# A change to a kernel

A Trainium2 kernel in raw Bass. Each change is traced through the code before it is run; then its result is given, and at the end why.

## The inputs

From the reference program:

~~~python
D_MODEL = 2048
BATCH = 1
SEQ = 256
DEPTH = 1
POOL_WINDOWS = (2, 4, 8, 16)
POOL_GROUPS = 4
POOL_WIDTH = D_MODEL // 2
POOL_GROUP_DIM = POOL_WIDTH // POOL_GROUPS
GLA_HEADS = 4
GLA_KEY_DIM = D_MODEL // 2
GLA_VALUE_DIM = D_MODEL
GLA_HEAD_K = GLA_KEY_DIM // GLA_HEADS
GLA_HEAD_V = GLA_VALUE_DIM // GLA_HEADS
GLA_GATE_RANK = 16
GLA_GATE_TAU = 16.0
GLA_CHUNK = 64
D_FF = -(-8 * D_MODEL // (3 * 256)) * 256
N_BRANCHES = 2
EPS = 1e-6
IN_SIZES = (POOL_WIDTH, GLA_KEY_DIM, GLA_KEY_DIM, GLA_VALUE_DIM, GLA_GATE_RANK, GLA_VALUE_DIM, N_BRANCHES * D_MODEL)
D_IN = sum(IN_SIZES)
DEPTH_2 = 2
MEM_TOKENS = 256
ROPE_THETA = 10000.0
Q_BLOCK = 128
MLA_HEADS = D_MODEL // 256
QK_NOPE_DIM = 128
QK_ROPE_DIM = 64
QK_HEAD_DIM = QK_NOPE_DIM + QK_ROPE_DIM
V_HEAD_DIM = 128
Q_LORA_RANK = D_MODEL // 4
KV_LORA_RANK = D_MODEL // 8
MLA_WIDTH = MLA_HEADS * V_HEAD_DIM
CONV_WIDTH = D_MODEL // 4
CONV_K = 3
MEM_HEADS = 4
MEM_HEAD_DIM = D_MODEL // 16
def setup_inputs(seed=0):
    out = dict(first_inputs(seed))
    for name, value in second_inputs(seed + 1).items():
        if name != "x":
            out[name + "_2"] = value
    return out
def setup_inputs(seed=0):
    import zlib
    import numpy as np
    out = dict(_drawn_inputs(seed))
    spreads = {}
    factors = {'b_branch_gates': 8.0,
     'q_norm_g_2': 8.0,
     'kv_norm_g_2': 8.0,
     'mem_norm_g_2': 8.0,
     'post_norm_g_2': 3.627}
    for name, (base, spread) in spreads.items():
        noise = np.random.default_rng([zlib.crc32(name.encode()), seed]).standard_normal(out[name].shape)
        drawn = base * np.exp(spread * noise) if base else spread * noise
        out[name] = __import__('jax').numpy.asarray(drawn.astype(out[name].dtype))
    for name, factor in factors.items():
        out[name] = (out[name] * factor).astype(out[name].dtype)
    return out
~~~

## The kernel

This version passes the check below. Parts that the changes do not touch are left out, as marked.

~~~python
from contextlib import ExitStack
import numpy as np
import concourse.bass as bass
from concourse import mybir
F32 = mybir.dt.float32
F32R = mybir.dt.float32r
I32 = mybir.dt.int32
ACT = mybir.ActivationFunctionType
ALU = mybir.AluOpType
AX = mybir.AxisListType
T = 256
DM = 2048
# ... lines 13 to 67 left out
def weight_groups(a):
# ... lines 69 to 109 left out
    for l in range(2):
# ... lines 111 to 115 left out
        def ukv(j):
            add(f"ukv{l}{j}", "kvT", w_kv, 512 * j, kts=range(2), ev=("d", 1))
# ... lines 118 to 126 left out
        ukv(0)
        gt(1)
        uq(2)
        ukv(1)
        gt(2)
        uq(3)
        ukv(2)
        add(f"gc{l}", "xT3", w_i, 1344, ev=("a", 2))
        ukv(3)
        add(f"xi{l}", "xT3", w_i, 1856)
        add(f"gb{l}_", "xT3", w_i, 832)
        for c in range(4):
            add(f"o{l}{c}", "yT", w_o, 512 * c, kts=KO, ev=("a" if (l, c) == (0, 3) else "d", 2))
# ... lines 140 to 144 left out
        self.first, self.end, self.evac, self.slabs, self.slab_at = {}, {}, {}, [], []
# ... lines 146 to 192 left out
ROUNDS = ((56, 60, 63, 69), (70, 74, 77, 81), (96, 100, 103, 107), (118, 122, 125, 129), (140, 144, 147, 151),
# ... lines 194 to 196 left out
SEMAPHORES = """mm hi lo ev_a ev_d nh sq st_r st_v rstd scl sq0 warm xsq xrd xss msq mrd mss hT_h hT_l pool_m wp_h wp_l dT_h dT paT_h paT_l gu g_h la_m la_d la_a zq zo d_zq d_zo
qk_c sc_m g_c sd sc_e e_m lev_m dg v_h at_d a_h av_m on_d oT_h oT_l sig mix_d mx_r mix_t mix_h mix_l mem_h mem_l rp rp_a xr xt_t
xt_h xt_l mk_t mk_c f_t f_h f_l fs_d sc mx ex rl pt_t pt_c pv ys yt_t y_h y_l ql_t ql_h ql_l kv_t kv_h kv_l kp_t kp_c qm_t
# ... lines 200 to 204 left out
    def wait_ge(self, sem, value):
        if self.seen.get(id(sem), 0) < value:
            self.seen[id(sem)] = value
            self.engine.wait_ge(sem, value)
class Memory:
    pass
def buffers(nc, ctx):
    m = Memory()
    base = 1152
    def at(name, shape, off, dt=F32):
        return nc.alloc_sbuf_tensor_at(name, shape, dt, offset=base + int(off * 1024))
# ... lines 216 to 219 left out
    m.pb = {i: ctx.enter_context(nc.psum_tensor(f"pb{i}", [128, 512], F32)) for i in (4, 5, 6, 7)}
# ... lines 221 to 277 left out
    m.facc = at("facc", [128, 2, DM], RC + 16)
    m.FST = [at(f"fst{i}", [128, 2, 512], RC + 32 + 4 * i) for i in range(2)]
    m.fT = [halves("fT0", 12, RA, RA + 12), halves("fT1", 12, RC + 40, RC + 52)]
    m.BC2 = at("BC2", [128, DM], RA + 24)
    m.xT3 = halves("xT3", 16, RB, RB + 16)
    m.turned = at("turned", [128, 4, T], 4.5)
    m.squares = [at("sqq", [128, 4, 4, 2, 32], 8), at("sqo", [128, 4, 4, 2, 32], 214.5)]
    m.across = at("across", [128, 4, 4, 2, 32], 218.5)
    m.yT = halves("yT", 16, RA, RA + 16)
    m.qlT = halves("qlT", 4, RA + 8, RA + 24)
    m.kvT = halves("kvT", 2, RA + 6, RA + 22)
    m.qT = [halves(f"qT{i}", 2, RC + 16 + 4 * i, RC + 18 + 4 * i) for i in range(2)]
    m.qTr = [halves(f"qTr{i}", 1, RC + 24 + 2 * i, RC + 25 + 2 * i) for i in range(2)]
    m.kT = [halves(f"kT{i}", 2, RC + 28 + 4 * i, RC + 30 + 4 * i) for i in range(2)]
    m.qmT = halves("qmT", 4, RC + 28, RC + 32)
    m.mkS = halves("mkS", 4, RC + 36, RC + 40)
    m.vt = at("vt", [128, 2, 8, 128], RC + 36)
    m.gates = [at(f"gt{i}", [128, 2, 512], RC + 44 + 4 * i) for i in range(4)]
# ... lines 296 to 301 stand in the diff
    m.rtmp = [at(f"rt{i}", [128, 2, 2, 32], 220 + 0.5 * i) for i in range(4)]
    m.cosT = at("cosT", [128, 2, 32], 222)
    m.sinT = at("sinT", [128, 2, 32], 222.25)
    m.invf = at("invf", [128, 32], 222.5)
    m.posi = at("posi", [128, 2], 222.625, I32)
    m.WO2 = at("WO2", [128, 2, DM], RC + 16)
    m.BC3 = at("BC3", [128, DM], RC + 36)
    m.uT = [at(f"uT{l}", [128, 4, T], 200 + 8 * l) for l in range(2)]
    m.cT = [at(f"cT{l}", [128, 4, T], 204 + 8 * l) for l in range(2)]
    m.acts = {"hT": m.hT, "paT": m.paT, "mixT": m.mixT, "memT": m.memT, "x2T": m.x2T, "fT0": m.fT[0], "fT1": m.fT[1],
              "xT3": m.xT3, "qlT": m.qlT, "kvT": m.kvT, "yT": m.yT}
    used = [0]
    def stat(n):
        used[0] += n
        return m.st[:, used[0] - n:used[0]]
    m.neg_half, m.pf, m.ones, m.first = stat(2), stat(2), stat(1), stat(1)
# ... lines 318 to 320 left out
    m.three = stat(2)
# ... lines 322 to 343 left out
def part(c):
    return slice(c * 512, (c + 1) * 512)
def piece(k):
    return next(i for i, (_, end) in enumerate(PIECES) if k < end)
def ready(p, act, k, layer):
    if act in ("hT", "x2T", "xT3"):
        n = {"hT": 0, "x2T": 0, "xT3": 16 * (layer + 1)}[act]
        return ("hT_l" if act == "hT" else "xt_l"), n + k + 1
    if act in ("paT", "oT"):
        return act + "_l", k + 1
    if act == "mixT":
        return "mix_l", k // 2 + 1
    if act in ("memT", "memA", "memB"):
        return "mem_l", k // 4 + 1 if act == "memT" else {"memA": 4, "memB": 20}[act] + k + 1
    if act in ("qlT", "kvT"):
        return act[:2] + "_l", (4 if act == "qlT" else 2) * layer + k + 1
# ... lines 360 to 366 stand in the diff
    x_in = a["x"].rearrange("b (h p) d -> p (b h) d", p=128)
    def load(j):
        g, kts, _ = p.slabs[j]
        r = m.raw[j % NRAW][:, 0:len(kts) * g.n].rearrange("p (k n) -> p k n", n=g.n)
        o = 0
        for ap, n in g.cols:
            if j >= NRAW:
                w.wait_ge(s["lo"], p.split[j - NRAW])
            e.dma_start(r[:, :, o:o + n], ap[kts[0] * 128:(kts[-1] + 1) * 128, :].rearrange("(k p) n -> p k n", p=128)
                        ).then_inc(s[f"raw{j % NRAW}"], 16)
            o += n
    def load_x(i):
        k = slice(*PIECES[i])
        e.dma_start(m.xT[:, k, :], a["xT"][:, k, :]).then_inc(s[f"d_t{i}"], 16)
    def spread(dst, src):
        e.dma_start(dst[:, :], src.broadcast_to([128, DM])).then_inc(s["d_bc"], 16)
    def memory_again(n):
        for c in range(4):
# ... lines 385 to 391 stand in the diff
                w.wait_ge(s["f_l"], 22)
            e.dma_start(m.memS[n][c % 2][:, :, :], a["memT"][:, 4 * c:4 * c + 4, :]).then_inc(s[f"d_m{c}"], 16)
    def across(src, sem, at0, waits):
        for a in range(4):
            for r in range(4):
                if r % 2 == 0:
                    yield at0 + 2 * a + r // 2
                for sm, value in waits:
                    w.wait_ge(s[sm], value)
                e.dma_start(m.across[32 * r:32 * r + 32, a, :, :, :], src[32 * a:32 * a + 32, r, :, :, :]
                            ).then_inc(s[sem], 16)
    def background():
        yield 9
        e.dma_start(m.poolM[:, :, :, :].rearrange("p a g t -> p (a g t)"), cpool).then_inc(s["d_pm"], 16)
        yield 13
        e.dma_start(m.wpool[:, :, :], a["w_pool"][0].rearrange("g (c p) d -> p (g c) d", p=128)).then_inc(s["d_wp"], 16)
# ... lines 408 to 433 left out
        w.wait_ge(s["mm"], p.end["ya3"])
# ... lines 435 to 441 left out
        for c in range(4):
            yield 483 + 3 * c
            w.wait_ge(s["mm"], p.end["yb3"])
# ... lines 445 to 450 left out
        w.wait_ge(s["mm"], p.end["mv0"])
        spread(m.BC2, a["norm_ffn_post"])
        yield from memory_again(0)
        for l in range(2):
            yield p.first[f"ql{l}"] + ROUNDS[5][2] + 2
# ... lines 456 to 521 left out
def tensor_program(nc, s, m, p):
# ... lines 523 to 525 left out
    bank = {}
    def free(b):
        if b in bank:
            w.wait_ge(s[bank[b][0]], bank[b][1])
    def turn(b, j, src):
        w.wait_ge(s["d_id"], 16)
        for half in range(2):
            o = j * T + half * 128
            ins = e.transpose(pb[b][:, o:o + 128], src[half], ident[:, :])
        return ins
    def turn_pair(b, src, f0):
        for j in range(2):
            ins = turn(b, j, [src[:, half, (f0 + j) * 128:(f0 + j + 1) * 128] for half in range(2)])
        return ins
    def row_sums(at0, src, sem, value, done, stat):
        yield at0
# ... lines 542 to 544 left out
        for half in range(2):
            ins = e.matmul(pb[5][:, half:half + 1], src[:, half * 128:half * 128 + 128], m.ones, start=True, stop=True)
        ins.then_inc(s[done], 1)
        bank[5] = ("st_v", RS[stat])
    def pool(c):
        for i in range(2):
# ... lines 551 to 555 left out
            for f in range(2):
# ... lines 557 to 559 left out
                ins = e.matmul(pb[4 + i][:, o + 128:o + T], late, win[:, 1, 128:T], start=False, stop=True,
                               skip_group_check=True)
            ins.then_inc(s["pool_m"], 1)
        for i in range(2):
# ... lines 564 to 567 left out
            for f in range(2):
                o, cols = pb[4 + i][:, f * T:(f + 1) * T], slice(f * 128, (f + 1) * 128)
                for h in range(2):
# ... lines 571 to 573 left out
                    ins = e.matmul(o, wh[:, cols], dl, start=False, stop=(h == 1))
            ins.then_inc(s["pool_m"], 1)
            bank[4 + i] = ("paT_l", 2 * j + 2)
    def decay():
        for i in range(4):
# ... lines 579 to 586 left out
            bank[b] = ("la_d", 3 * i + 1)
    def head(h):
        V, E = m.HV[h], m.E
        at0 = p.end[f"v{h}"]
        yield at0 + 2
# ... lines 592 to 594 left out
        for half in range(2):
            for ft in range(2):
                c0, o = h * 256 + ft * 128, half * 256 + ft * 128
                ins = e.matmul(pb[4][:, o:o + 128], m.la[:, half, c0:c0 + 128], m.cM[:, half * 128:half * 128 + 128],
                               start=True, stop=True)
        ins.then_inc(s["sc_m"], 1)
        bank[4] = ("g_c", 2 * h + 1)
        for i in range(2):
            yield at0 + 22 + i
            free(4 + i)
            w.wait_ge(s["e_m"], 16 * h + 16)
            for j in range(4):
                for ft in range(2):
                    ins = e.matmul(pb[4 + i][:, j * 128:j * 128 + 128], E[:, 4 * i + j, 0, ft, :], E[:, 4 * i + j, 1, ft, :],
                                   start=(ft == 0), stop=(ft == 1))
            ins.then_inc(s["lev_m"], 1)
            bank[4 + i] = ("at_d", 9 * h + 1 + 2 * i)
        yield at0 + 31
        w.wait_ge(s["at_d"], 9 * h + 9)
        w.wait_ge(s["ev_d"], p.evac[f"v{h}"])
        for half, of in ((0, ((0, 0),)), (1, ((2, 0), (1, 1)))):
            for i, (block, rows) in enumerate(of):
                for n, (x, y) in enumerate(((0, 0), (0, 1), (1, 0))):
                    ins = e.matmul(pb[4 + half][:, :], m.ATS[x][:, block, :], V[y][:, rows, :], start=(i == 0 and n == 0),
                                   stop=(block < 2 and n == 2))
            ins.then_inc(s["av_m"], 1)
        bank[4], bank[5] = ("on_d", 2 * h + 1), ("on_d", 2 * h + 2)
    def mix_turns():
        c = 3
        for i in range(2):
# ... lines 625 to 628 left out
            bank[6 + i] = ("mix_l", 2 * c + i + 1)
    def mk_turns(l):
        for i in range(2):
# ... lines 632 to 635 left out
            bank[6 + i] = ("mk_c", 2 * l + i + 1)
    def residual_turns(r, ats):
        for i in range(8):
# ... lines 639 to 643 left out
            bank[b] = ("xt_l", 16 * r + 2 * i + 2)
    def lat_turns(l, name, n, at0):
        S = m.S2[S2_OF[name]]
        for i in range(n):
            yield at0 + i
# ... lines 649 to 653 left out
            bank[6 + i] = (f"{name}_l", (l * n + i + 1) * 2)
    def attention(l, r, which):
        idx = 2 * (6 * l + r)
        if which == 0:
# ... lines 658 to 660 left out
            if r < 2:
# ... lines 662 to 664 left out
                for ln in range(2):
                    h = 2 * r + ln
                    for qh in range(2):
# ... lines 668 to 670 left out
                        ins = e.matmul(o, m.qmT[1][:, h, qs], m.mkS[0][:, h, :], start=False, stop=True)
                    ins.then_inc(s["sc"], 1)
            else:
# ... lines 674 to 676 left out
                w.wait_ge(s["ev_d"], p.evac[f"ukv{l}{r - 2}"])
                (qh_, ql_), (kh_, kl_) = m.qT[j], m.kT[j]
                for ln in range(2):
                    for qh in range(2):
# ... lines 681 to 685 left out
                        ins = e.matmul(o, m.qTr[j][ln][:, 0, qs], m.kpeT[1][:, 0, :], start=False, stop=True)
                    ins.then_inc(s["sc"], 1)
        if which == 1:
            for ln in range(2):
                free(6 + ln)
                w.wait_ge(s["ex"], 2 * (idx + ln) + 2)
                for kk in range(2):
                    ins = turn(6 + ln, kk, [m.P[ln][:, qh, kk * 128:kk * 128 + 128] for qh in range(2)])
                ins.then_inc(s["pt_t"], 1)
                bank[6 + ln] = ("pt_c", idx + ln + 1)
        if which == 2:
            for ln in range(2):
                h = 2 * r + ln if r < 2 else 2 * (r - 2) + ln
                w.wait_ge(s["pt_c"], idx + ln + 1)
                for qh in range(2):
                    for kk in range(2):
                        v = m.mv[l][:, kk, h * 128:h * 128 + 128] if r < 2 else m.vt[:, kk, h, :]
                        ins = e.matmul(pb[4 + ln][:, qh * 128:qh * 128 + 128], m.PT[ln][:, kk, qh * 128:qh * 128 + 128], v,
# ... lines 704 to 715 stand in the diff
        w.wait_ge(s["ev_a"], p.evac[f"uq{l}{j}"])
        for f in range(2):
            ins = turn(6, f, [S[:, half, f * 192:f * 192 + 128] for half in range(2)])
        ins.then_inc(s["uq_t"], 1)
        bank[6] = ("uq_l", 4 * l + j + 1)
    def uqr_turn(l, j):
        free(7)
        w.wait_ge(s["rp"], RP[f"uq{l}{j}"])
        turn(7, 0, [m.rope_o[:, half, :] for half in range(2)]).then_inc(s["uqr_t"], 1)
        bank[7] = ("uqr_l", 2 * (4 * l + j + 1))
    def layer(l):
        L = p.first[f"ql{l}"]
        yield from lat_turns(l, "ql", 2, L + 19)
        yield from lat_turns(l, "kv", 1, L + 39)
        yield L + 41
# ... lines 731 to 733 left out
        bank[7] = ("kp_l", l + 1)
        for i in range(2):
# ... lines 736 to 739 left out
            bank[6 + i] = ("qm_l", 2 * l + i + 1)
        for r in range(2):
            for which in range(4):
                yield L + ROUNDS[r][which]
                attention(l, r, which)
                if r == 1 and which == 0:
                    yield L + UQ_N[0]
                    uq_turn(l, 0)
                if r == 1 and which == 2:
# ... lines 749 to 754 left out
        for r in range(2, 6):
            for which in range(4):
                yield L + ROUNDS[r][which]
                attention(l, r, which)
# ... lines 759 to 764 left out
        for i in range(2):
# ... lines 766 to 769 left out
            bank[6 + i] = ("u_c", 2 * l + i + 1)
        for i in range(2):
# ... lines 772 to 775 left out
            bank[6 + i] = ("gbm", 2 * l + i + 1)
    def background():
# ... lines 778 to 787 left out
        for l in range(2):
# ... lines 789 to 791 left out
            yield from layer(l)
# ... lines 793 to 798 left out
    for i, g in enumerate(p.groups):
        acc = m.pm[i % 2]
        layer_of = int(g.name[2:3]) if g.act in ("xT3", "qlT", "kvT") and g.name[:2] != "uk" else 0
        if g.act in ("xT3", "qlT", "kvT", "yT"):
            layer_of = 1 if p.first[g.name] >= p.first["ql1"] else 0
        for k in g.kts:
# ... lines 805 to 816 left out
            elif g.act in ("fT0", "fT1"):
# ... lines 818 to 826 left out
            at0 = (n - p.slabs[j][2]) * g.n
            c = slice(at0, at0 + g.n)
            first, last = k == g.kts[0], k == g.kts[-1]
            if g.swap:
                o = acc[0:96, 0, 0:T]
                hs, ls = (x[:, 6 * at0:6 * at0 + 96] for x in (h, l))
                e.matmul(o, hs, ah[:, kk, :], start=first, stop=False)
                e.matmul(o, ls, ah[:, kk, :], start=False, stop=False)
                ins = e.matmul(o, hs, al[:, kk, :], start=False, stop=last)
            elif n == 0:
                for x, y, sem in ((ah, h, "hi"), (al, h, "hT_l"), (ah, l, "lo")):
                    w.wait_ge(s[sem], 1)
                    for half in range(2):
                        ins = e.matmul(acc[:, half, :], x[:, 0, half * 128:half * 128 + 128], y[:, c], start=(sem == "hi"),
                                       stop=False)
            elif g.name.startswith("ukv"):
                for b in range(2):
                    o, c = acc[:, 0, b * T:(b + 1) * T], slice(at0 + b * 128, at0 + b * 128 + 128)
# ... lines 845 to 847 left out
                c = slice(at0 + 256, at0 + 512)
                for half in range(2):
# ... lines 850 to 852 left out
                    ins = e.matmul(o, al[:, kk, t], h[:, c], start=False, stop=last, skip_group_check=True)
            else:
                for half in range(1 if g.name == LAST else 2):
# ... lines 856 to 859 left out
                    ins = e.matmul(o, al[:, kk, t], h[:, c], start=False, stop=last)
            if g.name != LAST:
                ins.then_inc(s["mm"], 1)
            elif last:
                ins.then_inc(s["half"], 1)
# ... lines 865 to 869 left out
    for i, k in enumerate(g.kts):
# ... lines 871 to 875 left out
        e.matmul(acc[:, 1, :], al[:, k, 128:T], h[:, c], start=False, stop=(k == g.kts[-1])).then_inc(s["mm"], 1)
def scalar_program(nc, s, m, xT, lead, p):
# ... lines 878 to 885 left out
    e.activation(m.first, m.ones, ACT.Copy).then_inc(s["sq0"], 1)
# ... lines 887 to 894 left out
    def view(b, n=2):
        return m.pb[b][:, 0:n * T].rearrange("p (n t) -> p n t", t=T)
    def heads_copied(h):
# ... lines 898 to 900 left out
        e.activation(m.HQ[h][:, :, :, :].rearrange("p h f (a t) -> p f h a t", a=4),
                     m.across[:, :, 0:2, :, :].rearrange("p a f h t -> p f h a t"), ACT.Copy).then_inc(s["qk_c"], 1)
        for half in range(2):
            e.activation(m.HK[h][:, 1 - half, :, :].rearrange("p f (a t) -> p f a t", a=4),
                         m.across[:, :, 2:4, half, :].rearrange("p a f t -> p f a t"), ACT.Copy).then_inc(s["qk_c"], 1)
    def high_across(h):
        for k in range(4):
            w.wait_ge(s["d_zo"], 256 * h + 256)
            e.activation(m.oT[h][0][:, k, :].rearrange("p (h a t) -> p h a t", h=2, a=4),
                         m.across[:, :, k, :, :].rearrange("p a h t -> p h a t"), ACT.Copy, scale=m.gcol("gla", k)
                         ).then_inc(s["oT_h"], 1)
    def high_gain(b, dst, k0, gname, g0, sem):
        w.wait_ge(s["d_gain"], 16)
        for j in range(2):
            e.activation(dst[:, k0 + j, :], view(b)[:, j, :], ACT.Copy, scale=m.gcol(gname, g0 + j)).then_inc(s[sem], 1)
    def taken(i, name, dst, func=ACT.Copy, scale=None, n=512):
        acc = m.pm[p.groups.index(p.g[name]) % 2]
        w.wait_ge(s["mm"], p.end[name])
        for half in range(2):
            e.activation(dst[:, half, 0:n], acc[:, half, 0:n], func, scale=m.rs[scale][:, half:half + 1]
                         ).then_inc(s["ev_a"], 1)
    def out_squares(name, key, c):
        acc = m.pm[p.groups.index(p.g[name]) % 2]
        w.wait_ge(s["mm"], p.end[name])
        for half in range(2):
            squares(acc[:, half, :], m.ssq[key][:, half * 4 + c:half * 4 + c + 1])
    def out_last(name, dst):
        acc = m.pm[p.groups.index(p.g[name]) % 2]
        for half in range(2):
            e.activation(dst[:, half, part(3)], acc[:, half, :], ACT.Copy).then_inc(s["ev_a"], 1)
    def attention(l, r, which):
        idx = 2 * (6 * l + r)
        if which == 0:
            for ln in range(2):
                nb, ls = m.lane[ln][1], m.lane[ln][2]
# ... lines 936 to 952 stand in the diff
                  "uq3": ("uq_t", 4 * l + 3)}[key]
        roped = {"uq0": f"kv{l}", "uq1": f"kv{l}", "uq2": f"uq{l}1", "uq3": f"uq{l}2"}[key]
        w.wait_ge(s["rstd"], RS[f"ql{l}"])
        w.wait_ge(s[before[0]], before[1])
        w.wait_ge(s["rp"], RP[roped])
        taken(0, f"uq{l}{j}", m.S2[S2_OF[key]], scale=f"ql{l}", n=384)
    def uq_copy(l, j):
        w.wait_ge(s["uq_t"], 4 * l + j + 1)
        if j >= 2:
            w.wait_ge(s["sc"], 12 * l + 2 * j + 2)
        e.activation(m.qT[j % 2][0][:, :, :], view(6), ACT.Copy).then_inc(s["uq_c"], 1)
    def uqr_copy(l, j):
        w.wait_ge(s["uqr_t"], 4 * l + j + 1)
        if j >= 2:
            w.wait_ge(s["sc"], 12 * l + 2 * j + 2)
        for ln in range(2):
            rows = slice(64 * ln, 64 * ln + 64)
            e.activation(m.qTr[j % 2][ln][rows, 0, :], m.pb[7][rows, 0:T], ACT.Copy).then_inc(s["uqr_c"], 1)
    def ukv_taken(l, j):
        name = f"ukv{l}{j}"
        acc = m.pm[p.groups.index(p.g[name]) % 2]
        w.wait_ge(s["mm"], p.end[name])
# ... lines 975 to 978 left out
        e.activation(m.vt[:, :, 2 * j:2 * j + 2, :], acc[:, 1, :].rearrange("p (a h d) -> p a h d", a=2, h=2), ACT.Copy
                     ).then_inc(s["uk_c"], 1)
        e.activation(m.kT[j % 2][0][:, :, :], acc[:, 0, :].rearrange("p (n t) -> p n t", n=2), ACT.Copy
                     ).then_inc(s["uk_c"], 1)
    def gate_taken(l, g):
        w.wait_ge(s["rstd"], RS[f"r{l + 1}"])
        if l:
            w.wait_ge(s["ys"], 24)
# ... lines 987 to 989 left out
    def memory_high(n, c):
        yield p.first[MEM_FROM[n]] + MEM_SPLITS[n][c]
        if n:
            w.wait_ge(s["ys"], 24)
            w.wait_ge(s["gb_t"], 2)
        else:
            w.wait_ge(s["mm"], p.end["d23"])
        w.wait_ge(s[f"d_m{c}"], 32 + 16 * n)
        for k in range(4):
            e.activation((m.memA, m.memB)[n][c // 2][0][:, c % 2 * 4 + k, :], m.memS[n][c % 2][:, k, :], ACT.Copy,
                         scale=m.gcol("mem1", 4 * c + k)).then_inc(s["mem_h"], 1)
    def residual_high(r, i, b, gname, over):
        w.wait_ge(s["xt_t"], 8 * r + i + 1)
        w.wait_ge(s["mm"], p.end[over])
# ... lines 1004 to 1008 left out
    def layer(l):
        L = p.first[f"ql{l}"]
# ... lines 1011 to 1019 left out
        if l:
            for i in range(2):
# ... lines 1022 to 1024 left out
                e.activation(m.mkT[1][:, 2 * i:2 * i + 2, :], view(6 + i), ACT.Copy).then_inc(s["mk_c"], 1)
# ... lines 1026 to 1046 left out
        for half in range(2):
            e.activation(m.S2[1][:, half, 0:256], m.S2[1][:, half, 0:256], ACT.Copy, scale=m.rs[f"kv{l}"][:, half:half + 1]
# ... lines 1049 to 1053 left out
        e.activation(m.mkS[0][:, :, :], m.mkT[l][:, :, :], ACT.Copy).then_inc(s["mk_h"], 1)
        yield L + 42
        w.wait_ge(s["kp_t"], l + 1)
        if l:
            w.wait_ge(s["pv"], 12)
        e.activation(m.kpeT[0][:, :, :], view(7, 1), ACT.Copy).then_inc(s["kp_c"], 1)
        yield p.end[f"qm{l}"]
        w.wait_ge(s["ql_t"], 2 * l + 2)
        w.wait_ge(s["sq"], SQ[f"ql{l}"])
        taken(0, f"qm{l}", m.S2[0], scale=f"r{r}")
        for i in range(2):
            yield L + 51 + 2 * i
            w.wait_ge(s["qm_t"], 2 * l + i + 1)
            e.activation(m.qmT[0][:, 2 * i:2 * i + 2, :], view(6 + i), ACT.Copy).then_inc(s["qm_c"], 1)
        yield L + ROUNDS[0][0] + 2
        attention(l, 0, 0)
        yield p.end[f"gt{l}3"]
# ... lines 1071 to 1084 stand in the diff
        yield p.end[f"uq{l}1"]
        uq_taken(l, 1)
        yield p.end[f"ukv{l}0"]
        ukv_taken(l, 0)
        yield L + UQ_N[1] + 1
        uq_copy(l, 1)
        yield L + UQ_R[1] + 1
        uqr_copy(l, 1)
        for rr in range(2, 6):
            yield L + ROUNDS[rr][0] + 2
            attention(l, rr, 0)
            if rr < 4:
                yield p.end[f"gt{l}{rr - 1}"]
                gate_taken(l, rr - 1)
            if rr == 4:
                yield p.end[f"gc{l}"]
# ... lines 1101 to 1107 stand in the diff
                uq_taken(l, rr)
            if rr < 5:
                yield p.end[f"ukv{l}{rr - 1}"]
                ukv_taken(l, rr - 1)
            if rr < 4:
                yield L + UQ_N[rr] + 1
                uq_copy(l, rr)
            if rr < 4:
                yield L + UQ_R[rr] + 1
                uqr_copy(l, rr)
        for i in range(2):
            yield L + 172 + 2 * i
            w.wait_ge(s["u_t"], 2 * l + i + 1)
            w.wait_ge(s["pv"], 12 * l + 4)
            e.activation(m.uT[l][:, 2 * i:2 * i + 2, :], view(6 + i), ACT.Copy).then_inc(s["u_c"], 1)
        for i in range(2):
            yield L + 187 + i
            w.wait_ge(s["mm"], p.end[f"uq{l}3"])
            w.wait_ge(s["gbm"], 2 * l + i + 1)
            e.activation(m.yT[0][:, 8 + 2 * i:10 + 2 * i, :], m.cT[l][:, 2 * i:2 * i + 2, :], ACT.Copy
# ... lines 1128 to 1138 left out
        else:
# ... lines 1140 to 1142 left out
            w.wait_ge(s["mm"], p.end[LAST])
            squares(acc[:, 1, :], m.ssq["lay1"][:, 7:8])
    def background():
        for k in range(16):
            yield k - 1 if k < 2 else k // 2
            w.wait_ge(s[f"d_t{piece(k)}"], 16)
            e.activation(m.hT[0][:, k, :], m.xT[:, k, :], ACT.Copy, scale=m.lead[:, k:k + 1]).then_inc(s["hT_h"], 1)
# ... lines 1150 to 1152 left out
        def pooled(c):
            for i in range(2):
# ... lines 1155 to 1157 left out
                e.activation(m.dT[0][:, ft0:ft0 + 2, :], view(4 + i), ACT.Copy).then_inc(s["dT_h"], 1)
# ... lines 1159 to 1162 left out
        for i in range(2):
# ... lines 1164 to 1166 left out
            e.activation(m.wpS[0][:, 4 * i:4 * i + 4, :], m.wpool[:, 4 * i:4 * i + 4, :], ACT.Copy).then_inc(s["wp_h"], 1)
# ... lines 1168 to 1175 left out
        e.activation(m.wguS[:, :], m.wgu[:, :], ACT.Copy).then_inc(s["gu"], 1)
        yield p.end["g"]
        w.wait_ge(s["mm"], p.end["g"])
        e.activation(m.glrT[:, :], m.pm[0][0:96, 0, 0:T], ACT.Copy).then_inc(s["g_h"], 1)
# ... lines 1180 to 1184 left out
        for h in range(4):
# ... lines 1186 to 1197 left out
            w.wait_ge(s["mm"], p.end[f"v{h}"])
            for half in range(2):
                e.activation(m.HV[h][0][:, half, :], acc[:, half, :], ACT.Copy, scale=m.rs["x"][:, half:half + 1]
# ... lines 1201 to 1206 left out
            e.activation(m.G[:, 0:2, :, :], G, ACT.Copy).then_inc(s["g_c"], 1)
            w.wait_ge(s["g_c"], 2 * h + 1)
            e.activation(m.G[:, 2, :, :], m.G[:, 0, :, :], ACT.Copy).then_inc(s["g_c"], 1)
# ... lines 1210 to 1228 left out
            e.activation(m.ATS[0][:, :, :], m.AT[:, :, :], ACT.Copy).then_inc(s["a_h"], 1)
# ... lines 1230 to 1233 left out
        for c in range(4):
# ... lines 1235 to 1242 left out
            for i in range(2):
# ... lines 1244 to 1249 left out
                e.activation(m.mixT[0][:, 4 * c + 2 * i:4 * c + 2 * i + 2, :],
                             view(6 + i) if c == 3 else m.turned[:, 2 * i:2 * i + 2, :], ACT.Copy).then_inc(s["mix_h"], 1)
# ... lines 1252 to 1258 left out
        for c in range(4):
            yield 500 + 2 * c
            w.wait_ge(s["mm"], p.end["gb3"])
            w.wait_ge(s[f"d_m{c}"], 16)
            e.activation(m.memT[0][:, 4 * c:4 * c + 4, :], m.memR[c][:, :, :], ACT.Copy).then_inc(s["mem_h"], 1)
# ... lines 1264 to 1276 left out
        for i in range(2):
            yield p.end["mk0"] + 3 + 2 * i
            w.wait_ge(s["mk_t"], i + 1)
            e.activation(m.mkT[0][:, 2 * i:2 * i + 2, :], view(6 + i), ACT.Copy).then_inc(s["mk_c"], 1)
# ... lines 1281 to 1285 left out
        for q, (c0, n) in enumerate(PARTS):
            for c in range(c0, c0 + n):
# ... lines 1288 to 1292 left out
                for i in range(2):
                    yield p.end[f"fu{c}"] + 10 + i
                    k = 4 * (c - c0) + 2 * i
                    w.wait_ge(s["mm"], p.end["mv0"] if q < 2 else p.end[f"d{q - 2}3"])
                    w.wait_ge(s["sq"], SQ["r0"])
                    w.wait_ge(s["f_t"], c + 1)
                    e.activation(m.fT[q % 2][0][:, k:k + 2, :], m.turned[:, 2 * i:2 * i + 2, :], ACT.Copy
                                 ).then_inc(s["f_h"], 1)
            if q == 1:
                for c in range(4):
                    yield p.end[f"d0{c}"]
                    acc = m.pm[p.groups.index(p.g[f"d0{c}"]) % 2]
                    w.wait_ge(s["mm"], p.end[f"d0{c}"])
                    w.wait_ge(s["xr"], 8)
                    e.activation(m.facc[:, :, part(c)], acc[:, :, :], ACT.Copy).then_inc(s["ev_a"], 1)
# ... lines 1308 to 1313 left out
        for l in range(2):
            yield from layer(l)
# ... lines 1316 to 1318 left out
    for j, (g, kts, _) in enumerate(p.slabs):
# ... lines 1320 to 1325 left out
        if p.slot[j] >= NSPLIT:
            w.wait_ge(s["mm"], p.end["gb1_"])
        elif j >= NSPLIT:
            w.wait_ge(s["mm"], p.slab_end(j - NSPLIT))
        if g.swap:
            e.activation(six(h, len(kts)), once(r, len(kts)), ACT.Copy).then_inc(s["hi"], 1)
        elif g.gain is None:
            n = len(kts) * g.n
            e.activation(h[:, 0:n], r[:, 0:n], ACT.Copy).then_inc(s["hi"], 1)
        else:
            for i, k in enumerate(kts):
                c = slice(i * g.n, (i + 1) * g.n)
                e.activation(h[:, c], r[:, c], ACT.Copy, scale=m.gcol(g.gain, k)).then_inc(s["hi"], 1)
    while due <= p.steps:
        due = next(bg, p.steps + 1)
def vector_program(nc, s, m, p):
# ... lines 1342 to 1344 left out
    def view(b, n=2):
        return m.pb[b][:, 0:n * T].rearrange("p (n t) -> p n t", t=T)
    def turn(src, at0, sem, written, value):
        yield at0
        w.wait_ge(s[written], value)
        for row in range(4):
            of = src[32 * row:32 * row + 32, :, :].rearrange("p h (k r c) -> p h k r c", r=4, c=32)
            for r in range(4):
                if r % 2 == 0:
                    yield at0 + 2 * row + r // 2
                to = m.turned[32 * r:32 * r + 32, :, :].rearrange("p k (h a t) -> p h k a t", h=2, a=4)
                ins = e.transpose(to[:, :, :, row, :], of[:, :, :, r, :])
        ins.then_inc(s[sem], 1)
# ... lines 1358 to 1360 left out
    def low_across(h):
        w.wait_ge(s["d_gain"], 16)
        for k in range(4):
            w.wait_ge(s["oT_h"], 4 * h + k + 1)
            for half in range(2):
                hi, lo = (x[:, k, half * 128:half * 128 + 128].rearrange("p (a t) -> p a t", a=4) for x in m.oT[h])
                ins = e.scalar_tensor_tensor(lo, m.across[:, :, k, half, :], m.gcol("gla", k), hi.bitcast(F32), ALU.mult,
                                             ALU.subtract)
            ins.then_inc(s["oT_l"], 1)
    def low_turned(i, dst, k0, after, value, sem):
        w.wait_ge(s[after], value)
        e.tensor_tensor(dst[1][:, k0:k0 + 2, :], m.turned[:, 2 * i:2 * i + 2, :], dst[0][:, k0:k0 + 2, :].bitcast(F32),
                        ALU.subtract).then_inc(s[sem], 1)
    def low(b, dst, k0, n, after, value, sem):
        w.wait_ge(s[after], value)
        e.tensor_tensor(dst[1][:, k0:k0 + n, :], view(b, n), dst[0][:, k0:k0 + n, :].bitcast(F32), ALU.subtract
                        ).then_inc(s[sem], 1)
    def low_gain(b, dst, k0, gname, g0, after, value, sem):
        w.wait_ge(s["d_gain"], 16)
        w.wait_ge(s[after], value)
        for j in range(2):
            e.scalar_tensor_tensor(dst[1][:, k0 + j, :], view(b)[:, j, :], m.gcol(gname, g0 + j),
                                   dst[0][:, k0 + j, :].bitcast(F32), ALU.mult, ALU.subtract).then_inc(s[sem], 1)
    def variance(name, width, squares, four=True):
        src = m.ssq[name]
        w.wait_ge(s["sq"], squares)
        if four:
# ... lines 1388 to 1423 left out
    def last_halves():
# ... lines 1425 to 1429 left out
        e.tensor_scalar(m.three, m.sum["lay1"], 1.0 / DM, EPS, ALU.mult, ALU.add).then_inc(s["st_r"], 1)
        red[0] += 1
        for half in range(2):
            w.wait_ge(s["sq"], SQ[LAST] - 1 + half)
            w.wait_ge(s["st_r"], red[0])
            e.scalar_tensor_tensor(m.var["lay1"][:, half:half + 1], m.ssq["lay1"][:, 4 * half + 3:4 * half + 4], 1.0 / DM,
                                   m.three[:, half:half + 1], ALU.mult, ALU.add).then_inc(s["st_v"], 1)
# ... lines 1437 to 1462 left out
    def memory_low(n, c):
# ... lines 1464 to 1470 left out
        for k in range(4):
            w.wait_ge(s["mem_h"], 16 * n + 4 + 4 * c + k + 1)
            e.scalar_tensor_tensor(piece[1][:, c % 2 * 4 + k, :], m.memS[n][c % 2][:, k, :], m.gcol("mem1", 4 * c + k),
                                   piece[0][:, c % 2 * 4 + k, :].bitcast(F32), ALU.mult, ALU.subtract
                                   ).then_inc(s["mem_l"], 1)
    def rope(src, dst, heads, first):
# ... lines 1477 to 1489 left out
        e.tensor_tensor(d1, v[0], v[1], ALU.subtract).then_inc(s["rp"], 1)
        w.wait_ge(s["rp"], first + 4)
        e.tensor_tensor(d2, v[2], v[3], ALU.add).then_inc(s["rp"], 1)
    def rope_tables():
# ... lines 1494 to 1509 left out
        step(e.tensor_tensor, ql, q, qh, ALU.subtract)
# ... lines 1511 to 1525 left out
    def attention(l, r, which):
        idx = 2 * (6 * l + r)
        scale = 128.0 ** -0.5 if r < 2 else 192.0 ** -0.5
        for ln in range(2):
            n = idx + ln
            mx, nb, ls, rl = m.lane[ln]
            if which == 0:
# ... lines 1533 to 1535 left out
                w.wait_ge(s["mx"], 2 * n + 1)
                e.tensor_scalar(nb, mx, -scale, None, ALU.mult).then_inc(s["mx"], 1)
            if which == 1:
                w.wait_ge(s["ex"], 2 * n + 2)
                e.reciprocal(rl, ls).then_inc(s["rl"], 1)
            if which == 2:
                w.wait_ge(s["pt_t"], n + 1)
                e.tensor_copy(m.PT[ln][:, :, :], m.pb[6 + ln][:, :].rearrange("p (k t) -> p k t", k=2)
                              ).then_inc(s["pt_c"], 1)
            if which == 3:
                h = 2 * r + ln if r < 2 else 2 * (r - 2) + ln
                g = 3 if r < 2 else h // 4
                w.wait_ge(s["pv"], n + 1)
                w.wait_ge(s["rl"], n + 1)
                w.wait_ge(s["ev_a"], p.evac[f"gt{l}{g}"])
                for qh in range(2):
# ... lines 1552 to 1560 stand in the diff
        for ln in range(2):
            rows, other = slice(64 * ln, 64 * ln + 64), slice(64 - 64 * ln, 128 - 64 * ln)
            q = m.qTr[j % 2][ln]
            w.wait_ge(s["uqr_c"], 2 * (4 * l + j) + ln + 1)
            e.tensor_tensor(q[other, 0, :], m.pb[7][rows, 0:T], q[rows, 0, :].bitcast(F32), ALU.subtract
                            ).then_inc(s["uqr_l"], 1)
    def uq_rope(l, j):
        S = m.S2[S2_OF[f"uq{j}"]][:, :, 0:384].rearrange("p a (h d) -> p a h d", h=2)
        O = m.rope_o[:, :, :].rearrange("p a (h d) -> p a h d", h=2)
        w.wait_ge(s["ev_a"], p.evac[f"uq{l}{j}"])
        if l or j:
            w.wait_ge(s["uqr_t"], 4 * l + j)
        rope((S[:, :, :, 128:160], S[:, :, :, 160:192]), (O[:, :, :, 0:32], O[:, :, :, 32:64]), 2, RP[f"uq{l}{j}"] - 6)
    def layer(l):
        L = p.first[f"ql{l}"]
        yield p.end[f"ql{l}"]
# ... lines 1577 to 1593 left out
        e.tensor_tensor(m.mkS[1][:, :, :], m.mkT[l][:, :, :], m.mkS[0][:, :, :].bitcast(F32), ALU.subtract
                        ).then_inc(s["mk_l"], 1)
        yield L + 42
        low(7, m.kpeT, 0, 1, "kp_c", l + 1, "kp_l")
        for i in range(2):
            yield L + 51 + 2 * i
            low(6 + i, m.qmT, 2 * i, 2, "qm_c", 2 * l + i + 1, "qm_l")
        for r in range(6):
            one, two, three, four = (L + x for x in ROUNDS[r])
            yield one + 1
            attention(l, r, 0)
            if r == 1:
                yield L + UQ_N[0] + 1
                uq_low(l, 0)
            yield one + 4
            attention(l, r, 1)
            yield two + 1
# ... lines 1611 to 1616 stand in the diff
            if r == 0:
                yield p.end[f"uq{l}0"]
                uq_rope(l, 0)
            if r == 5:
                yield p.end[f"xi{l}"]
                acc = banks(f"xi{l}")
                w.wait_ge(s["mm"], p.end[f"xi{l}"])
                w.wait_ge(s["ev_a"], p.evac[f"gc{l}"])
# ... lines 1625 to 1631 stand in the diff
                uq_rope(l, r)
                yield L + UQ_N[r] + 1
                uq_low(l, r)
            if 1 <= r <= 4:
                yield p.end[f"ukv{l}{r - 1}"] + 1
                w.wait_ge(s["uk_c"], 2 * (4 * l + r))
                k, acc = m.kT[(r - 1) % 2], banks(f"ukv{l}{r - 1}")
                e.tensor_tensor(k[1][:, :, :], acc[:, 0, :].rearrange("p (n t) -> p n t", n=2), k[0][:, :, :].bitcast(F32),
                                ALU.subtract).then_inc(s["ev_d"], 1)
            if 1 <= r <= 3:
                yield L + UQ_R[r] + 1
                uqr_low(l, r)
        for ft in range(4):
            if ft % 2 == 0:
                yield L + 175 + ft
            n = 20 * l + 5 * ft
# ... lines 1648 to 1662 left out
        w.wait_ge(s["mm"], p.end[f"gb{l}_"])
# ... lines 1664 to 1667 left out
        for i in range(2):
# ... lines 1669 to 1672 left out
            e.tensor_tensor(cv, view(6 + i), cv, ALU.mult).then_inc(s["gbm"], 1)
            w.wait_ge(s["c_h"], 2 * l + i + 1)
            e.tensor_tensor(m.yT[1][:, 8 + 2 * i:10 + 2 * i, :], cv, m.yT[0][:, 8 + 2 * i:10 + 2 * i, :].bitcast(F32),
                            ALU.subtract).then_inc(s["c_l"], 1)
# ... lines 1677 to 1701 left out
    def head(h):
        at0 = p.end[f"v{h}"]
        E, AT, G = m.E, m.AT, m.G
        yield at0
# ... lines 1706 to 1709 left out
        for half in range(2):
            w.wait_ge(s["v_h"], 2 * h + half + 1)
            e.scalar_tensor_tensor(m.HV[h][1][:, half, :], acc[:, half, :], m.rs["x"][:, half:half + 1],
                                   m.HV[h][0][:, half, :].bitcast(F32), ALU.mult, ALU.subtract).then_inc(s["ev_d"], 1)
        for n, (l, mm) in enumerate(WORKED):
            yield at0 + 4 + n
# ... lines 1716 to 1718 left out
            if l == 7:
                end, middle = (G[:, b, :, c:c + 1].broadcast_to([128, 2, 64]) for b, c in ((0, 0), (1, 63)))
                e.tensor_tensor(E[:, 7, 0, :, 0:64], end, G[:, 0, :, 0:64], ALU.subtract).then_inc(s["sd"], 1)
# ... lines 1722 to 1726 left out
            if l != 6:
                to = strided(G, 256 + mm - 1, (257, 2), (2 * mm, 128 // mm), (0, mm))
                e.tensor_tensor(key_columns(E, l, mm), to, woven(G, 256, mm), ALU.subtract).then_inc(s["sd"], 1)
            if l == 0:
                e.tensor_copy(query_columns(E, l, mm), woven(G, 0, mm)).then_inc(s["sd"], 1)
            else:
                since = strided(G, mm, (255, 2), (2 * mm, 128 // mm), (0, mm))
                e.tensor_tensor(query_columns(E, l, mm), woven(G, 0, mm), since, ALU.subtract).then_inc(s["sd"], 1)
        for n, (l, mm) in enumerate(WORKED):
            if n % 2 == 0:
                yield at0 + 13 + n
# ... lines 1738 to 1742 left out
            else:
                keys, queries = woven(m.HK[h], 0, mm), woven(m.HQ[h], 0, mm)
                ke, qe = key_columns(E, l, mm), query_columns(E, l, mm)
# ... lines 1746 to 1751 left out
        for i in range(2):
            yield at0 + 23 + i
# ... lines 1754 to 1767 left out
        yield at0 + 25
# ... lines 1769 to 1775 left out
        yield at0 + 28
# ... lines 1777 to 1779 left out
        e.tensor_tensor(m.ATS[1][:, :, :], AT[:, :, :], m.ATS[0][:, :, :].bitcast(F32), ALU.subtract).then_inc(s["at_d"], 1)
        if h:
            yield at0 + 30
            low_across(h - 1)
        R = m.ring[2 + h % 2]
        for half in range(2):
            yield at0 + 32 + half
# ... lines 1787 to 1795 left out
        yield at0 + (36 if h < 3 else 33)
# ... lines 1797 to 1800 left out
    def pooled(c):
        for i in range(2):
            ft0, j = 4 * c + 2 * i, 2 * c + i
            yield POOL[c] + 1 + i
            low(4 + i, m.dT, ft0, 2, "dT_h", j + 1, "dT")
# ... lines 1806 to 1809 left out
    def decay():
# ... lines 1811 to 1824 left out
        for i in range(4):
# ... lines 1826 to 1828 left out
            e.tensor_tensor(lo, lo, m.latmp[:, i, :], ALU.subtract).then_inc(s["la_d"], 1)
    def background():
        w.wait_ge(s["d_t0"], 16)
        for k in range(16):
            yield k - 1 if k < 2 else k // 2
            w.wait_ge(s["hT_h"], k + 1)
            e.scalar_tensor_tensor(m.hT[1][:, k, :], m.xT[:, k, :], m.lead[:, k:k + 1], m.hT[0][:, k, :].bitcast(F32),
                                   ALU.mult, ALU.subtract).then_inc(s["hT_l"], 1)
# ... lines 1837 to 1839 left out
        for i in range(2):
            yield POOL[0] - 3 + i
            w.wait_ge(s["wp_h"], i + 1)
            e.tensor_tensor(m.wpS[1][:, 4 * i:4 * i + 4, :], m.wpool[:, 4 * i:4 * i + 4, :],
                            m.wpS[0][:, 4 * i:4 * i + 4, :].bitcast(F32), ALU.subtract).then_inc(s["wp_l"], 1)
# ... lines 1845 to 1847 left out
        e.tensor_tensor(m.wguS[32:64, :], m.wgu[32:64, :], m.wguS[32:64, :].bitcast(F32), ALU.subtract).then_inc(s["gu"], 1)
        yield p.end["g"] + 1
        w.wait_ge(s["g_h"], 1)
        e.tensor_tensor(m.glrT[64:96, :], m.pm[0][64:96, 0, 0:T], m.glrT[64:96, :].bitcast(F32), ALU.subtract
# ... lines 1852 to 1857 left out
        for c in range(4):
            for br in range(2):
# ... lines 1860 to 1862 left out
                w.wait_ge(s["mm"], p.end[name])
# ... lines 1864 to 1871 left out
            for br in range(2):
# ... lines 1873 to 1875 left out
                w.wait_ge(s["mm"], p.end[name])
# ... lines 1877 to 1882 left out
            if c == 3:
                yield from rope_tables()
                for i in range(2):
                    yield p.end[f"yb{c}"] + 6 + i
                    low(6 + i, m.mixT, 4 * c + 2 * i, 2, "mix_h", 2 * c + i + 1, "mix_l")
# ... lines 1888 to 1892 left out
        for c in range(3):
            yield p.end[f"wo{c}"]
            scaled_out(f"wo{c}", m.WO, c, m.BC, 16, SQ[f"wo{c}"])
            if c == 1:
                for i in range(4):
                    yield 501 + 2 * i
                    w.wait_ge(s["mem_h"], i + 1)
                    e.tensor_tensor(m.memT[1][:, 4 * i:4 * i + 4, :], m.memR[i][:, :, :],
                                    m.memT[0][:, 4 * i:4 * i + 4, :].bitcast(F32), ALU.subtract).then_inc(s["mem_l"], 1)
# ... lines 1902 to 1920 left out
        for q, (c0, n) in enumerate(PARTS):
            for c in range(c0, c0 + n):
                yield p.end[f"fu{c}"]
                acc, S = banks(f"fu{c}"), m.FST[c % 2]
                w.wait_ge(s["mm"], p.end[f"fu{c}"])
# ... lines 1926 to 1933 left out
            for d in ((1,) if q == 2 else (2, 3) if q == 3 else ()):
                for c in range(4):
# ... lines 1936 to 1940 left out
                    w.wait_ge(s["mm"], p.end[name])
# ... lines 1942 to 1957 left out
        yield from layer(0)
        yield from residual(1, "lay0", m.WO2, ("ev_d", p.evac["o02"]))
        yield from layer(1)
# ... lines 1961 to 1964 left out
    for j, (g, kts, _) in enumerate(p.slabs):
# ... lines 1966 to 1971 left out
        if g.swap:
            e.tensor_tensor(six(l, len(kts)), once(r, len(kts)), six(h, len(kts)).bitcast(F32), ALU.subtract
                            ).then_inc(s["lo"], 1)
        elif g.gain is None:
            n = len(kts) * g.n
            e.tensor_tensor(l[:, 0:n], r[:, 0:n], h[:, 0:n].bitcast(F32), ALU.subtract).then_inc(s["lo"], 1)
        else:
            w.wait_ge(s["d_gain"], 16)
            for i, k in enumerate(kts):
                c = slice(i * g.n, (i + 1) * g.n)
                e.scalar_tensor_tensor(l[:, c], r[:, c], m.gcol(g.gain, k), h[:, c].bitcast(F32), ALU.mult, ALU.subtract
# ... lines 1983 to 2040 left out
~~~

## The check

Each version is built for the chip and then run in the instruction-level simulator with its race detector on. The run must end, and the outputs must be finite and agree with the reference within bounds. A version can fail by a data race, a semaphore race, a deadlock, NaN or inf, wrong values, a read of memory that it has not written, or a refusal by the build. The simulator fills memory that was never written with NaN and refuses most reads of bytes that still belong to an earlier tile. The race detector takes semaphore waits and drains, with what follows from them, as order. Queue order serves between TensorE's matmuls and transposes, except in the row-tile case below; on another engine it does not order a compute instruction's write after an earlier compute instruction's read, whatever the distance. It also counts as data races, when nothing orders them, two engines on one PSUM bank and 32-partition quadrant, reads included; two matmuls from different row tiles of one tiling mode into one bank and quadrant; and two Pool instructions in which different Q7 cores both read or both write the same 16 partitions, the cores being counted from each operand's start partition. A wait on an engine's compute instruction covers its earlier compute instructions. Most reads of SBUF or PSUM bytes last written under another tensor's name are refused, padding included.

## Change 1, to the kernel above

~~~diff
--- before.py
+++ after.py
@@ -296,6 +296,8 @@
     m.S2 = [at(f"s2{i}", [128, 2, 512], RC + 60 + 4 * i) for i in range(2)]
     m.P = [at("P0", [128, 2, T], 4.5), at("P1", [128, 2, T], 6.5)]
     m.PT = [at("PT0", [128, 2, T], 8.5), at("PT1", [128, 2, T], 216)]
+    m.PP = at("PP", [128, 2, 2, T], 4.5)
+    m.yR = at("yR", [128, 2, T], 2.5)
     m.kpeT = halves("kpeT", 1, 10.5, 218)
     m.kpd = at("kpd", [128, 2, 128], 218)
     m.rope_o = at("rope_o", [128, 2, 128], 219)
@@ -360,7 +362,7 @@
     if k in (8, 9, 10, 11):
         return "c_l", 2 * layer + (k - 8) // 2 + 1
     r, ln = ((k - 12) // 2, k % 2) if k >= 12 else (2 + k // 2, k % 2)
-    return "y_l", 12 * layer + 2 * r + ln + 1
+    return "y_l", 7 * layer + r + 1 + (r == 5 and ln)
 def sync_program(nc, s, m, a, cst, cpool, gains, out, p):
     e = nc.sync
     w = Waits(e)
@@ -385,7 +387,7 @@
             yield p.first[MEM_FROM[n]] + MEM_LOADS[n][c]
             if n:
                 w.wait_ge(s["mm"], p.end["mv1"])
-                w.wait_ge(s["yt_t"], 12)
+                w.wait_ge(s["yt_t"], 7)
             if c >= 2:
                 w.wait_ge(s["mem_l"], 16 * n + 4 + 4 * (c - 1))
             elif n == 0 and c == 1:
@@ -704,12 +706,12 @@
                                        start=(kk == 0), stop=(kk == 1))
                 ins.then_inc(s["pv"], 1)
                 bank[4 + ln] = ("ys", 2 * (idx + ln) + 2)
-        if which == 3:
+        if which == 3 and r == 5:
             for ln in range(2):
                 free(6 + ln)
                 w.wait_ge(s["ys"], 2 * (idx + ln) + 2)
                 turn(6 + ln, 0, [m.P[ln][:, qh, 0:128] for qh in range(2)]).then_inc(s["yt_t"], 1)
-                bank[6 + ln] = ("y_l", idx + ln + 1)
+                bank[6 + ln] = ("y_l", 7 * l + r + ln + 1)
     def uq_turn(l, j):
         S = m.S2[S2_OF[f"uq{j}"]]
         free(6)
@@ -936,17 +938,19 @@
                 scale = 128.0 ** -0.5 if r < 2 else 192.0 ** -0.5
                 w.wait_ge(s["mx"], 2 * (idx + ln) + 2)
                 if idx:
-                    w.wait_ge(s["yt_t"], idx + ln - 1)
+                    w.wait_ge(s["yt_t"], 7 * l + r if r else 7 * l - 1 + ln)
                 for qh in range(2):
                     e.activation(m.P[ln][:, qh, :], m.pb[4 + ln][:, qh * T:qh * T + T], ACT.Exp, bias=nb[:, qh:qh + 1],
                                  scale=scale, accum_out=ls[:, qh:qh + 1]).then_inc(s["ex"], 1)
-        if which == 1:
+        if which == 1 and r < 5:
+            k = 12 + 2 * r if r < 2 else 2 * (r - 2)
+            w.wait_ge(s["yt_t"], 7 * l + r + 1)
+            e.activation(m.yT[0][:, k:k + 2, :], m.yR[:, :, :], ACT.Copy).then_inc(s["y_h"], 1)
+        elif which == 1:
             for ln in range(2):
-                k = 12 + 2 * r + ln if r < 2 else 2 * (r - 2) + ln
-                if k in (6, 7):
-                    w.wait_ge(s["mm"], p.end[f"ukv{l}3"])
-                w.wait_ge(s["yt_t"], idx + ln + 1)
-                e.activation(m.yT[0][:, k:k + 1, :], view(6 + ln, 1), ACT.Copy).then_inc(s["y_h"], 1)
+                w.wait_ge(s["mm"], p.end[f"ukv{l}3"])
+                w.wait_ge(s["yt_t"], 7 * l + r + ln + 1)
+                e.activation(m.yT[0][:, 6 + ln:7 + ln, :], view(6 + ln, 1), ACT.Copy).then_inc(s["y_h"], 1)
     def uq_taken(l, j):
         key = f"uq{j}"
         before = {"uq0": ("kv_t", l + 1), "uq1": ("qm_t", 2 * l + 2), "uq2": ("uq_t", 4 * l + 2),
@@ -1071,14 +1075,14 @@
         gate_taken(l, 3)
         yield p.end[f"uq{l}0"]
         uq_taken(l, 0)
-        yield L + ROUNDS[0][3] + 1
+        yield L + ROUNDS[0][2] + 7
         attention(l, 0, 1)
         yield L + ROUNDS[1][0] + 2
         attention(l, 1, 0)
         uq_copy(l, 0)
         yield L + UQ_R[0] + 1
         uqr_copy(l, 0)
-        yield L + ROUNDS[1][3] + 1
+        yield L + ROUNDS[1][2] + 7
         attention(l, 1, 1)
         yield p.end[f"gt{l}0"]
         gate_taken(l, 0)
@@ -1101,7 +1105,7 @@
                 w.wait_ge(s["uq_t"], 4 * l + 4)
                 w.wait_ge(s["rp"], RP[f"uq{l}3"])
                 taken(0, f"gc{l}", m.S2[0], scale=f"r{r}")
-            yield L + ROUNDS[rr][3] + 1
+            yield L + ROUNDS[rr][2] + 7 if rr < 5 else L + ROUNDS[rr][3] + 1
             attention(l, rr, 1)
             if rr < 4:
                 yield p.end[f"uq{l}{rr}"]
@@ -1552,9 +1556,22 @@
                     e.scalar_tensor_tensor(m.P[ln][:, qh, 0:128], m.pb[4 + ln][:, qh * 128:qh * 128 + 128], rl[:, qh:qh + 1],
                                            m.gates[g][:, qh, (h % 4) * 128:(h % 4) * 128 + 128], ALU.mult, ALU.mult
                                            ).then_inc(s["ys"], 1)
-            if which == 4:
-                k = 12 + 2 * r + ln if r < 2 else 2 * (r - 2) + ln
-                low(6 + ln, m.yT, k, 1, "y_h", n + 1, "y_l")
+            if which == 4 and r == 5:
+                low(6 + ln, m.yT, 6 + ln, 1, "y_h", 7 * l + r + ln + 1, "y_l")
+        if which == 4 and r < 5:
+            k = 12 + 2 * r if r < 2 else 2 * (r - 2)
+            w.wait_ge(s["y_h"], 7 * l + r + 1)
+            e.tensor_tensor(m.yT[1][:, k:k + 2, :], m.yR[:, :, :], m.yT[0][:, k:k + 2, :].bitcast(F32), ALU.subtract
+                            ).then_inc(s["y_l"], 1)
+    def results_turned(l, r, at0):
+        yield at0
+        w.wait_ge(s["ys"], 2 * (2 * (6 * l + r) + 2))
+        for a in range(4):
+            yield at0 + a
+            for c in range(4):
+                ins = e.transpose(m.yR[32 * c:32 * c + 32, :, :].rearrange("p n (h a t) -> p n h a t", h=2, a=4)[:, :, :, a, :],
+                                  m.PP[32 * a:32 * a + 32, :, :, 32 * c:32 * c + 32])
+        ins.then_inc(s["yt_t"], 1)
     def uq_low(l, j):
         low(6, m.qT[j % 2], 0, 2, "uq_c", 4 * l + j + 1, "uq_l")
     def uqr_low(l, j):
@@ -1611,6 +1628,8 @@
             attention(l, r, 2)
             yield three + 2
             attention(l, r, 3)
+            if r < 5:
+                yield from results_turned(l, r, three + 2)
             if r == 1:
                 yield L + UQ_R[0] + 1
                 uqr_low(l, 0)
@@ -1625,7 +1644,7 @@
                 for half in range(2):
                     e.scalar_tensor_tensor(m.S2[0][:, half, :], acc[:, half, :], m.rs[f"r{l + 1}"][:, half:half + 1],
                                            m.S2[0][:, half, :], ALU.mult, ALU.mult).then_inc(s["ev_d"], 1)
-            yield four + 1
+            yield three + 8 if r < 5 else four + 1
             attention(l, r, 4)
             if 1 <= r <= 3:
                 yield p.end[f"uq{l}{r}"]
~~~

### Trace

1. The hunks, in order.
- buffers: new names `PP` [128,2,2,T] at 4.5 KiB and `yR` [128,2,T] at 2.5 KiB.
- `ready`: the `y_l` value becomes `7*layer + r + 1 + (r == 5 and ln)`.
- `memory_again`: the `yt_t` wait goes from 12 to 7.
- TensorE `attention` which 3: transposes kept for r == 5 only; new `bank[6+ln]` value.
- ScalarE `attention`: new `yt_t` wait before Exp; for r < 5 one copy `yR` to `yT[0]`; r == 5 still copies from banks 6, 7.
- ScalarE `layer`, two hunks: which 1 is placed at `ROUNDS[r][2] + 7`.
- VectorE: low half taken from `yR`; new `results_turned`, 16 transposes `PP` to `yR`, one `yt_t` increment.
- VectorE `layer`, two hunks: the call to `results_turned`; which 4 is placed at `three + 8`.

2. Counts. Per layer `yt_t` gets one increment from VectorE in each of rounds 0 to 4 (1..5) and two from TensorE in round 5 (6, 7). `y_h` and `y_l` follow the same pattern: 7 per layer, 14 in all. `ready`: layer 0, k=12 gives r=0, value 1; k=0 gives r=2, value 3; k=6 gives r=5, ln=0, value 6; k=7 gives 7; layer 1, k=7 gives 14. These agree with the producers. The sync wait for 7 is the end of layer 0, as 12 was before. `bank[6+ln]` at r=5 is 6 and 7, met by `low(6 + ln, m.yT, 6 + ln, ...)`.

3. Two engines now increment `yt_t`. Can a wait be met by different increments? TensorE's increment 6 follows `w.wait_ge(s["ys"], 2 * (idx + ln) + 2)` of round 5. That `ys` needs `rl`, which needs `ex` of round 5, and that Exp waited for `yt_t >= 7*l + 5`, VectorE's last increment. In layer 1 VectorE's increment 8 waits `ys >= 28`, which needs Exp of round 0, ln=1, which waited `yt_t >= 7*1 - 1 + 1 = 7`. The increments form one chain.

4. The Exp overwrite of `P`. For r ≥ 1 it waits `7*l + r`, the increment on the last transpose of round r−1; a wait on an engine's compute instruction covers its earlier compute instructions, so all 16 reads of those bytes are done. For l=1, r=0 the values 6 and 7 are the TensorE transposes of `P[0]` and `P[1]`. Closed by that wait.

5. The name `PP`. It spans 2·2·256·4 = 4096 bytes, 4.5 to 8.5 KiB. `P0` is 4.5 to 6.5 and `P1` is 6.5 to 8.5, so the geometry matches, with dim 1 as the lane. Who writes these bytes before the first read? The transpose reads `m.PP[32 * a:32 * a + 32, :, :, 32 * c:32 * c + 32]`, columns 0 to 127 of each (ln, qh). The last writer is `e.scalar_tensor_tensor(m.P[ln][:, qh, 0:128], ...)`, a write under the name `P0` or `P1`. The definition `m.P = [at("P0", ...), at("P1", ...)]` stands unchanged as context in the first hunk, and each is a separate `alloc_sbuf_tensor_at`. `m.PP` is new, so only added lines can name it, and the only one is this read. The check refuses most reads of bytes last written under another tensor's name. This happens at l=0, r=0, a=0, c=0, after `ys >= 2*(0+2) = 4`, on every schedule.

6. Is the transpose legal, so that the build lets the run start? The Trainium skill, "VectorE: DVE Perf Modes", says the VectorE transpose works on 32×32 blocks and goes to SBUF. Here the input is 32 partitions with free shape [2,2,32] and the output is 32 partitions with [n=2, h=2, t=32]; both are fp32 in SBUF and start at 0, 32, 64 or 96. Output dim 0 is the partition, and later steps are 256, 128 and 1 elements inside the row. There is one SBUF input, so the condition on two inputs in different quadrants does not arise. The mapping puts feature 32c+j on the partition and token qh·128 + 32a + t in the column, which is the full transpose. The low-half `tensor_tensor` has both SBUF inputs starting at partition 0. No refusal follows from these operands.

7. `yR` occupies 2.5 to 4.5 KiB, ending where `P0` begins. What else lives at 2.5 KiB is defined in lines left out (216 to 277), so an overlap with a live buffer cannot be decided. Its first read, the ScalarE copy, waits `yt_t >= 7*l + r + 1`, after all 16 writes under the name `yR`, which cover 4×4 blocks and so the whole tensor.

8. Reuse of `yR`, round r+1 writes against round r reads. ScalarE's read is covered if VectorE has passed `w.wait_ge(s["y_h"], 7 * l + r + 1)`, which it does at `three + 8` of round r. For the first printed rounds that is 63+8 = 71 against next transposes at 77+2 = 79, and 85 against 105. VectorE's own read of `yR` in the `tensor_tensor` that increments `y_l` is another matter: queue order does not order a later write after it. No printed VectorE line waits on `y_l`. In the old code `free(6 + ln)` on TensorE waited on `y_l`; that record is now dropped for r < 5. A cover could come from any wait chain through a later VectorE instruction. At r=0 the read stands at step 71, and round 1's `attention(l, 1, 0)` at 70+1 = 71 comes after it in program order. Its `mx` increments are waited for by ScalarE's Exp, whose `ex` VectorE waits for in which 1, before the next transposes. That chain covers the read. The same order holds in later rounds, since the generator is sequential.

9. Waits removed with the TensorE block for r < 5: `free(6+ln)`, the `ys` wait and the `y_l` bank record. Banks 6 and 7 then keep `("pt_c", idx + ln + 1)` from which 1, the right last reader, so `uq_turn` and `uqr_turn` still wait correctly. The `ys` wait ordered TensorE after VectorE's reads of banks 4 and 5. The record `bank[4 + ln] = ("ys", ...)` remains; whether which 0 calls `free` on it is in lines left out (658 to 685).

10. The earlier ScalarE placement. The copy at `ROUNDS[0][2] + 7` = 70 waits `yt_t >= 1`, issued by VectorE at steps 65 to 68 after `ys >= 4`. That needs `pv`, `rl` and `ev_a` of `gt3`, and `gate_taken(l, 3)` precedes the copy on ScalarE's queue. No cycle appears. The writes to `yT` columns 12, 13 come a little earlier; `qlT` at RA+8 covers columns 8 to 11 and `kvT` at RA+6 covers 6, 7, whose `ukv3` wait is kept in the r == 5 branch. Rounds 0 to 4 write columns 12 to 15 and 0 to 5, outside both.

11. Weighing. Counts, chains and operand shapes close. Open only through unseen lines are an overlap at 2.5 KiB and the bank 4/5 wait, both merely possible; a `yR` overlap could at the earliest show at the same first transpose. The read of `PP` over bytes last written as `P0` and `P1` is certain and is met at the first transpose of layer 0, round 0. The forecast is a refused read of bytes belonging to another tensor's name.

Verdict before the run: it reads memory that it has not written, or goes out of bounds (chance of passing: 4 in 100).

### Result

The version read memory that it had not written, or went out of bounds.

~~~text
RuntimeError: Attempt to read data for sbuf tensor PP_214 (id: 171) accessed memory that's potentially conflicting with
  - P0_210 (line 215, 
~~~

## Trying a fix

Step 5 found this fault. The message's `PP_214` is the tensor that `results_turned` reads, and `P0_210` is the name that last wrote the bytes; the message is cut after line 215. A repair must write and read the results under one name. Slicing both lanes from `PP` does so without changing any access.

~~~diff
--- before.py
+++ after.py
@@ -295,7 +295,7 @@
     m.gates = [at(f"gt{i}", [128, 2, 512], RC + 44 + 4 * i) for i in range(4)]
     m.S2 = [at(f"s2{i}", [128, 2, 512], RC + 60 + 4 * i) for i in range(2)]
-    m.P = [at("P0", [128, 2, T], 4.5), at("P1", [128, 2, T], 6.5)]
+    m.PP = at("PP", [128, 2, 2, T], 4.5)
+    m.P = [m.PP[:, ln, :, :] for ln in range(2)]
     m.PT = [at("PT0", [128, 2, T], 8.5), at("PT1", [128, 2, T], 216)]
-    m.PP = at("PP", [128, 2, 2, T], 4.5)
     m.yR = at("yR", [128, 2, T], 2.5)
     m.kpeT = halves("kpeT", 1, 10.5, 218)
~~~

The Exp, the gated result and both kinds of transpose now use the name `PP` on the same bytes, 4.5 to 8.5 KiB, so the refusal goes. Slicing a slice is already done in `rope` operands, so the build should take it. The counts of `yt_t`, `y_h` and `y_l` stay as traced. What remains is `yR` at 2.5 KiB, whose neighbours stand in left-out lines, and a wait that the removed TensorE transposes may have supplied. Chance of passing: 77 in 100.

The patched version passed the check.

The run confirms that one name for the bytes suffices: with the lanes sliced from `PP` the version ends with agreeing outputs, though it was not run on a chip. The patch only quiets the check while the program does the same as before, with the same addresses, waits and instructions. It gives up no part of the change. The forecast's doubts about `yR` and about a lost wait rested on left-out lines and did not come true.

## Why change 1 failed

The deciding rule is the check's: most reads of bytes last written under another tensor's name are refused, even where the addresses coincide. In the passing kernel TensorE read the same bytes as `m.P[ln][:, qh, 0:128]`, under the writer's name.

By the code, only the checker objects: the `ys` wait orders the read after the writes, so a chip would read the intended values (not run).

The trace in hindsight. Step 5 decided it. Step 10 is false where it calls ScalarE's new placement earlier and says that the writes to `yT` columns 12, 13 come a little earlier: in round 0 the old step `ROUNDS[0][3] + 1` and the new step `ROUNDS[0][2] + 7` are both 70, and in rounds 1 to 4 the new step is two later (84 against 82 in round 1). This had no bearing on the fault.

Step 7 (other buffers at 2.5 KiB) and step 9 (`free` of banks 4 and 5 before the scores) rested on left-out lines. The patched version keeps `yR` at 2.5 KiB and every wait of the failing version, and it passed, so the check found no overlap that it refuses, no race, no deadlock and no build refusal there. The message does not name the instruction; the first transpose of round 0 is likely.

To carry over. When a change adds a new tensor name over bytes that existing tensors hold, find the name under which those bytes were last written before each read. Most reads through a wider name pass only if their bytes were last written under that name, for instance through slices of the same allocation.
